# A change to a kernel

A Trainium2 kernel in raw Bass. Each change is traced through the code before it is run; then its result is given, and at the end why.

## The inputs

From the reference program:

~~~python
D_MODEL = 2048
BATCH = 1
SEQ = 256
DEPTH = 2
N_MIXERS = 2
N_HEADS = 16
HEAD_DIM = D_MODEL // N_HEADS
D_FF = 4 * D_MODEL
CONV_WIDTH = 3
Q_BLOCK = 128
N_ATTN_LAYERS = (DEPTH + 1) // 2
N_CONV_LAYERS = DEPTH // 2
N_MOD = 6
DEEPNORM_ALPHA = (2.0 * DEPTH) ** 0.25
DEEPNORM_BETA = (8.0 * DEPTH) ** -0.25
LN_EPS = 1e-5
MOD_INIT_SCALE = 0.1
kernel_name = "hybrid_stickbreak_shortconv_deepnorm_adaln"
_drawn_inputs = setup_inputs
def setup_inputs(seed: int = 0) -> dict:
    key = jax.random.key(seed)
    ks = jax.random.split(key, 20)
    d, f = D_MODEL, D_FF
    nrm = jax.random.normal
    x = nrm(ks[0], (BATCH, SEQ, d), jnp.float32)
    c = nrm(ks[1], (BATCH, d), jnp.float32)
    mod_w = nrm(ks[2], (DEPTH, d, N_MOD * d), jnp.float32) * (d ** -0.5) * MOD_INIT_SCALE
    mod_b = nrm(ks[3], (DEPTH, N_MOD * d), jnp.float32) * 0.01
    ln_g = 1.0 + 0.02 * nrm(ks[4], (DEPTH, 2, d), jnp.float32)
    ln_b = 0.02 * nrm(ks[5], (DEPTH, 2, d), jnp.float32)
    v_col_scale = jnp.concatenate([jnp.ones((2 * d,), jnp.float32),
                                   jnp.full((d,), DEEPNORM_BETA, jnp.float32)])
    attn_w_qkv = nrm(ks[6], (N_ATTN_LAYERS, d, 3 * d), jnp.float32) * (d ** -0.5) * v_col_scale
    attn_w_o = nrm(ks[7], (N_ATTN_LAYERS, d, d), jnp.float32) * (d ** -0.5) * DEEPNORM_BETA
    conv_w_in = nrm(ks[8], (N_CONV_LAYERS, d, 3 * d), jnp.float32) * (d ** -0.5)
    conv_w = nrm(ks[9], (N_CONV_LAYERS, CONV_WIDTH, d), jnp.float32) * (CONV_WIDTH ** -0.5)
    conv_b = nrm(ks[10], (N_CONV_LAYERS, d), jnp.float32) * 0.01
    conv_w_out = nrm(ks[11], (N_CONV_LAYERS, d, d), jnp.float32) * (d ** -0.5) * DEEPNORM_BETA
    mlp_w1 = nrm(ks[12], (DEPTH, d, f), jnp.float32) * (d ** -0.5) * DEEPNORM_BETA
    mlp_b1 = nrm(ks[13], (DEPTH, f), jnp.float32) * 0.01
    mlp_w2 = nrm(ks[14], (DEPTH, f, d), jnp.float32) * (f ** -0.5) * DEEPNORM_BETA
    mlp_b2 = nrm(ks[15], (DEPTH, d), jnp.float32) * 0.01
    return {"x": x, "c": c, "mod_w": mod_w, "mod_b": mod_b, "ln_g": ln_g, "ln_b": ln_b,
            "attn_w_qkv": attn_w_qkv, "attn_w_o": attn_w_o,
            "conv_w_in": conv_w_in, "conv_w": conv_w, "conv_b": conv_b, "conv_w_out": conv_w_out,
            "mlp_w1": mlp_w1, "mlp_b1": mlp_b1, "mlp_w2": mlp_w2, "mlp_b2": mlp_b2}
def setup_inputs(seed=0):
    import zlib
    import numpy as np
    out = dict(_drawn_inputs(seed))
    spreads = {}
    factors = {'mod_b': 5.646, 'conv_b': 8.0, 'mlp_b1': 8.0, 'mlp_b2': 5.372}
    for name, (base, spread) in spreads.items():
        noise = np.random.default_rng([zlib.crc32(name.encode()), seed]).standard_normal(out[name].shape)
        drawn = base * np.exp(spread * noise) if base else spread * noise
        out[name] = __import__('jax').numpy.asarray(drawn.astype(out[name].dtype))
    for name, factor in factors.items():
        out[name] = (out[name] * factor).astype(out[name].dtype)
    return out
~~~

## The kernel

This version passes the check below. Parts that the changes do not touch are left out, as marked.

~~~python
from contextlib import ExitStack
import numpy as np
import concourse.bass as bass
from concourse import mybir
F32 = mybir.dt.float32
F32R = mybir.dt.float32r
ALU = mybir.AluOpType
ACT = mybir.ActivationFunctionType
P = 128
CREDIT_RAW = 8
CREDIT_SPLIT = 4
CREDIT_BANKS = 2
# ... lines 13 to 15 left out
def build_trunk(nc, x, c, mod_w, mod_b, ln_g, ln_b, attn_w_qkv, attn_w_o,
                conv_w_in, conv_w, conv_b, conv_w_out, mlp_w1, mlp_b1, mlp_w2, mlp_b2, out):
    _, T, D = x.shape
    DEPTH = mod_w.shape[0]
    FF = mlp_w1.shape[2]
    KT = D // P
    TT = T // P
    HEADS = KT
    GC = 512
    GT = GC // P
    NCH = 8
    CK = KT // NCH
    NG = D // GC
    FC = FF // D
# ... lines 30 to 34 left out
    ZSCALE = float(P) ** -0.5
    LNS = 2 * DEPTH
    assert DEPTH == 2 and T == 2 * P and KT == 16 and conv_w.shape[1] == 3
# ... lines 38 to 50 left out
    QUARTERS = KT // GT
    PART_CH = GT // CK
    QK, QKV = 2 * NG, 3 * NG
# ... lines 54 to 57 left out
    CHUNKS = [(v, jj) for v, (_, _, jjs) in enumerate(VISITS) for jj in jjs]
    LAST_CHUNK = {v: n for n, (v, _) in enumerate(CHUNKS)}
    N_VISITS = len(VISITS)
    QC = QKV * PART_CH
# ... lines 62 to 64 left out
    MODT = UNITS * KT
    RING = 5
    WIDE = 2 * GC
    WT = WIDE // P
    HALVES = D // WIDE
    UNIT_ORDER = [GATE_M, SHIFT_F, SCALE_F, GATE_F, UNITS + SHIFT_M, UNITS + SCALE_M, UNITS + SHIFT_F,
                  UNITS + GATE_M, UNITS + SCALE_F, UNITS + GATE_F]
    GATES = [GATE_M, GATE_F, UNITS + GATE_M, UNITS + GATE_F]
    STARTS = QUARTERS + 1
# ... lines 74 to 79 stand in the diff
    def unit_of(b):
        return UNIT_ORDER[(b - STARTS) // HALVES], (b - STARTS) % HALVES
    def block_of(unit, half=HALVES - 1):
        return STARTS + HALVES * UNIT_ORDER.index(unit) + half
    def is_gate(b):
        return b >= STARTS and unit_of(b)[0] in GATES
    def previous_gate(b):
        return max(i for i in range(b) if is_gate(i))
    def gates_split(b):
        return sum(is_gate(i) for i in range(b + 1))
    def reduced(b):
        return sum(not is_gate(i) for i in range(2, b + 1))
# ... lines 92 to 104 stand in the diff
    TILES_FIRST = START_TILES
    X_LOAD, X_TURN = 9, 14
    HEAD_TILES = {s: 1 for s in range(3, 16) if s != 13} | {16: 2, 17: 2, 18: 2, 19: 2}
    N_HEAD_TILES = sum(HEAD_TILES.values())
    SCORES_AT = {N_O - 10: 0, N_O - 7: 1, N_O - 2: 2}
# ... lines 110 to 116 left out
    def start_tile(n):
        return PAIRS + (n - 1) * PAIRS // (LEADING - 1)
# ... lines 119 to 160 left out
    with ctx:
        def sb(name, shape, dt=F32):
            return ctx.enter_context(nc.sbuf_tensor(name, shape, dt))
        def sem(name):
            return ctx.enter_context(nc.semaphore(name))
        with ExitStack() as early:
            q_t = early.enter_context(nc.sbuf_tensor("q_t", [P, KT, T], F32))
            k_t = early.enter_context(nc.sbuf_tensor("k_t", [P, KT, T], F32))
            v_tok = early.enter_context(nc.sbuf_tensor("v_tok", [P, TT, D], F32))
            early.enter_context(nc.sbuf_tensor("under_res", [P, TT, D], F32))
        with ExitStack() as early:
            early.enter_context(nc.sbuf_tensor("under_hid", [P, 2, KT, T], F32R))
            spare_high = early.enter_context(nc.sbuf_tensor("spare_high", [P, SPARES, CK, GC], F32R))
            spare_low = early.enter_context(nc.sbuf_tensor("spare_low", [P, SPARES, CK, GC], F32R))
        hid_high = sb("hid_high", [P, KT, T], F32R)
        hid_low = sb("hid_low", [P, KT, T], F32R)
        y = sb("y", [P, KT, T])
        res = sb("res", [P, TT, D])
        h_high = sb("h_high", [P, KT, T], F32R)
        h_low = sb("h_low", [P, KT, T], F32R)
        raw = sb("raw", [P, NCH, CK, GC])
        w_high = sb("w_high", [P, SLOTS, CK, GC], F32R)
        w_low = sb("w_low", [P, SLOTS, CK, GC], F32R)
        mod_raw = sb("mod_raw", [P, RING, WIDE])
        mod_acc = sb("mod_acc", [P, 2, WIDE])
        gate_row = sb("gate_row", [P, D])
        stage = sb("stage", [P, 2, GT, T])
        with ExitStack() as before_tails:
            masked = before_tails.enter_context(nc.sbuf_tensor("masked", [P, P], F32R))
        gated = sb("gated", [P, GT, T + 2])
        ZC = T + P
# ... lines 192 to 194 left out
        gate_high = sb("gate_high", [P, WIDE], F32R)
        with ExitStack() as before_heads:
            gate_low = before_heads.enter_context(nc.sbuf_tensor("gate_low", [P, WIDE], F32R))
# ... lines 198 to 200 left out
        mod = sb("mod", [P, DEPTH * MODT])
        cond = sb("cond", [P, 2, KT])
# ... lines 203 to 205 left out
        ones = sb("ones", [P, P], F32R)
# ... lines 207 to 209 left out
        sums = sb("sums", [P, WT])
        moments = sb("moments", [P, TT, 2])
        roots = sb("roots", [P, TT, 3])
        SC1, A_, B_ = range(3)
        BY_PE = 2
# ... lines 215 to 220 stand in the diff
        gate_ps = [bank[4], bank[7]]
        def turned_sums(b):
            return bank[4], bank[1 if b == HEADS_BLOCK else 7]
        c_ps = bank[5][:, 0:KT]
        def start_ps(v):
            return bank[2 * (v % 2)], bank[2 * (v % 2) + 1]
        def x_in_ps(k):
            return bank[5 + k % GT // 2][:, T * (k % 2):T * (k % 2 + 1)]
        def h0_pieces(b):
            if b == 0:
                return [(slice(k, k + 1), stage[:, 0, k:k + 1]) for k in range(GT // 2)]
            return [(start_tiles(b), stage[:, 0, GT // 2:GT] if b == 1 else stage[:, (b - 1) % 2])]
        H0_PIECES = [sum(len(h0_pieces(i)) for i in range(b + 1)) for b in range(STARTS)]
        LEAD = 3
        STEPS = HEADS + 3
        MASK = 2.0 ** 100
        c_in = sem("c_in")
        c_turned = sem("c_turned")
        small_in = sem("small_in")
        x_in = sem("x_in")
        gate_in = sem("gate_in")
        rows_in = sem("rows_in")
        y_in = sem("y_in")
        consts = sem("consts")
        raw_in = [sem(f"raw_in{j}") for j in range(NCH)]
        mod_in = [sem(f"mod_in{r}") for r in range(RING)]
        raw_used = sem("raw_used")
        high_done = sem("high_done")
        chunk_mult = sem("chunk_mult")
        banks_free = sem("banks_free")
        parts_out = sem("parts_out")
        post_done = sem("post_done")
        rows_done = sem("rows_done")
        half_mult = sem("half_mult")
        rows_turned = sem("rows_turned")
        pads = sem("pads")
# ... lines 257 to 262 stand in the diff
        mod_reduced = sem("mod_reduced")
        mod_done = sem("mod_done")
        gate_done = sem("gate_done")
        turned = sem("turned")
        turned_out = sem("turned_out")
        cond_act = sem("cond_act")
        cond_dve = sem("cond_dve")
        coefs = sem("coefs")
        h_act = sem("h_act")
        h0_high = sem("h0_high")
        h0_done = sem("h0_done")
# ... lines 274 to 307 left out
        mod_rows_flat = mod_raw[:, :, :].rearrange("p r n -> p (r n)")
        g_last, b_last = mod_rows_flat[:, 0:D], mod_rows_flat[:, D:2 * D]
# ... lines 310 to 328 left out
        def chunk_slots(n):
            if n // NCH == END and n % NCH < SLOTS:
                halves = [t[:, :, :].rearrange("p k t -> p (k t)").rearrange("p (s c n) -> p s c n", s=SLOTS, c=CK)
                          for t in (h_high, h_low)]
# ... lines 333 to 339 left out
        scaled = flat(gated[:, :, :])[:, 0:TT * GC].rearrange("p (t n) -> p t n", t=TT)
        feat = stage[:, 1]
        def turned_h(q):
            return sig_rows[:, q * GC:(q + 1) * GC].rearrange("p (m t) -> p m t", m=GT)
        def cols(g):
            return slice(g * GC, (g + 1) * GC)
        def toks(t):
            return slice(t * P, (t + 1) * P)
        block = ctx.enter_context(nc.Block())
        @block.sync
        def _(sp_):
            mod_units = mod_rows[0].rearrange("p k (u n) -> p k u n", n=D)
            def weights(w):
                if w < W_MLP[0]:
                    return wo_rows, 0, (w - W_O) * GC
                if W_CIN <= w < W_COUT:
                    n, g = divmod(w - W_CIN, NG)
                    return cin_rows, 0, (1, 2, 0)[n] * D + g * GC
                if W_COUT <= w < W_MLP[1]:
                    return cout_rows, 0, (w - W_COUT) * GC
                layer = int(w >= W_MLP[1])
                f, g = divmod(w - W_MLP[layer], 2 * NG)
                if g < NG:
                    return w1_rows[layer], 0, f * D + g * GC
                return w2_rows[layer], f * KT, (g - NG) * GC
            def load_chunk(n):
                if n < N_O:
                    v, jj = CHUNKS[n]
                    r, g, _ = VISITS[v]
                    k = r * GT + CK * jj
                    src = qkv_rows[:, k:k + CK, g * GC:(g + 1) * GC]
                else:
                    rows, k0, col = weights(n // NCH)
                    k = k0 + CK * (n % NCH)
                    src = rows[:, k:k + CK, col:col + GC]
                sp_.wait_ge(raw_used, n + 1)
                sp_.dma_start(raw[:, n % NCH, :, :], src).then_inc(raw_in[n % NCH], 16)
            def load_tiles(i0, i1):
                for i in range(i0, i1):
# ... lines 379 to 384 stand in the diff
                        for a in range(2):
                            sp_.dma_start(mod_raw[:, i % RING, a * GC:(a + 1) * GC].rearrange("p (u n) -> p u n", u=2),
                                          mod_units[:, 2 * pair + a, 0:2, part_cols]).then_inc(mod_in[i % RING], 16)
                    elif b < QUARTERS:
                        sp_.dma_start(mod_raw[:, i % RING, :].rearrange("p (a n) -> p a n", a=2),
                                      mod_units[:, k, 0:2, b * GC:(b + 1) * GC]).then_inc(mod_in[i % RING], 16)
                    else:
                        unit, half = unit_of(b + 1)
                        col = unit % UNITS * D + half * WIDE
# ... lines 394 to 405 stand in the diff
                if n == X_LOAD:
                    sp_.dma_start(res[:, :, GC:D], x_rows[:, :, GC:D]).then_inc(x_in, 16)
                m = n - 1 if n < QC - 1 else n - AHEAD
                if FIRST_STEP <= m and (n < QC - 1 or n >= QC - 2 + AHEAD):
                    load_tiles(TILE_AT[m], TILE_AT[m] + TILES_OF[m])
            heads0 = TILE_AT[N_HEADS] - N_HEAD_TILES
            for i in range(AHEAD):
                load_chunk(N_HEADS + AHEAD + i)
                load_tiles(heads0 + i * N_HEAD_TILES // AHEAD, heads0 + (i + 1) * N_HEAD_TILES // AHEAD)
            load_tiles(TILE_AT[N_HEADS], TILE_AT[N_HEADS + AHEAD])
            for n in range(N_HEADS + 2 * AHEAD, N_CHUNKS):
                load_chunk(n)
                load_tiles(TILE_AT[n - AHEAD], TILE_AT[n - AHEAD + 1])
            o_rows = out[0].rearrange("(t p) d -> p t d", p=P)
            for t in range(TT):
                for q in range(NG):
                    if t == TT - 1 and q < BY_PE:
                        sp_.wait_ge(out_copied, q + 1)
                    else:
                        sp_.wait_ge(out_done, NG * t + q + 1 - (BY_PE if t == TT - 1 else 0))
                    sp_.dma_start(o_rows[:, t, cols(q)], res[:, t, cols(q)]).then_inc(out_dma, 16)
            sp_.wait_ge(out_dma, 16 * NG * TT)
        @block.gpsimd
        def _(pool):
# ... lines 430 to 432 left out
            pool.memset(ones[:].bitcast(F32), 1.0).then_inc(consts, 1)
# ... lines 434 to 447 left out
            def coefficients(n):
# ... lines 449 to 455 left out
                step(pool.tensor_scalar(k[:, SC1], mod[:, sc:sc + KT], 1.0, 1.0, ALU.add, ALU.mult))
                step(pool.tensor_tensor(k[:, A_], k[:, SC1], g, ALU.mult))
                step(pool.tensor_tensor(k[:, B_], k[:, SC1], b, ALU.mult))
                step(pool.tensor_tensor(k[:, B_], k[:, B_], mod[:, sh:sh + KT], ALU.add))
# ... lines 460 to 468 left out
        def _(act):
            batches = [
                [mod_b[0].rearrange("(k p) -> k p", p=P)],
                [mod_b[1].rearrange("(k p) -> k p", p=P)],
                [ln_g.rearrange("i j (k p) -> (i j k) p", p=P), ln_b.rearrange("i j (k p) -> (i j k) p", p=P)],
                [conv_w.rearrange("i w (k p) -> (i w k) p", p=P), conv_b.rearrange("i (k p) -> (i k) p", p=P)],
                [mlp_b1.rearrange("i (k p) -> (i k) p", p=P)],
# ... lines 476 to 490 stand in the diff
            def load_gate(n):
                unit = GATES[n]
                col = unit % UNITS * D
                act.dma_start(gate_row[:, :], mod_b[unit // UNITS, col:col + D].partition_broadcast(P)
# ... lines 495 to 500 left out
            def load_later(n, g):
                if g == 1:
                    load_gate(n + 1)
                elif n % 2 == 0 and g > 1:
                    load_y(n // 2, g - 2)
            def high(n):
                if n in GATE_AT:
                    b = GATE_AT[n]
                    act.wait_ge(mod_chain, block_chained(b))
                    if gates_split(b) > 1:
                        act.wait_ge(mod_sums, previous_gate(b) + 1)
                    act.activation(gate_high[:, :], mod_acc[:, b % 2, :], ACT.Copy).then_inc(gate_upper, 1)
# ... lines 513 to 523 left out
            def soft_log(s):
# ... lines 525 to 530 left out
                act.activation(e, e, ACT.Exp, scale=-1.0).then_inc(att_act, 1)
                act.wait_ge(att_act, 2 * s + 2)
                act.activation(e, e, ACT.Ln, bias=1.0).then_inc(att_l, 1)
            def visit_banks(v):
                r, g, _ = VISITS[v]
                if g >= QK:
                    rows = v_tok[:, :, cols(g - QK)]
                    return [(start_ps(v)[t][:, :], rows[:, t, :]) for t in range(TT)]
                rows = flat((q_t, k_t)[g // NG][:, g % NG * GT:(g % NG + 1) * GT, :])
                return [(start_ps(v)[b][:, :], rows[:, b * 2 * T:(b + 1) * 2 * T]) for b in range(2)]
            def take_out(v):
                act.wait_ge(chunk_mult, LAST_CHUNK[v] + 1 + CREDIT_SPLIT)
                r, g, _ = VISITS[v]
                for src, dst in visit_banks(v):
                    ins = act.activation(dst, src, ACT.Copy,
                                         scale=ZSCALE if r == QUARTERS - 1 and g < NG else 1.0)
                ins.then_inc(parts_out if goes_on(v + 2) else banks_free, 1)
            def put_back(v):
                act.wait_ge(parts_out, sum(goes_on(u) for u in range(2, v + 1)))
                for dst, src in visit_banks(v):
                    ins = act.activation(dst, src, ACT.Copy)
# ... lines 552 to 558 stand in the diff
                                       scale=coef0[:, t:t + 1], bias=mod[:, t:t + 1]).then_inc(h_act, 1)
                    act.wait_ge(h_act, ks.stop)
                    act.activation(h_high[:, ks, :], rows, ACT.Copy).then_inc(h0_high, 1)
            def attend(a):
                act.wait_ge(att_cum, a + 1)
                if a >= 3:
                    act.wait_ge(att_o, a - 2)
                act.activation(probs[:, a % 3, :], z_ps[a][:, 0:ZC], ACT.Exp).then_inc(att_a, 1)
# ... lines 567 to 569 left out
            for n in range(1, N_O + SLOTS):
# ... lines 571 to 582 left out
                if n % QC == QC - 1 and n // QC + 1 < QUARTERS:
                    make_h0(n // QC + 2)
                if n == QC:
                    load_gate(0)
            def empty(par, dst):
                act.activation(dst(0), bank[2 * par][:, :], ACT.Copy)
                act.activation(dst(1), bank[2 * par + 1][:, :], ACT.Copy).then_inc(banks_free, 1)
            def copy_rows(par, dst):
                act.activation(dst[:, 0, :], bank[2 * par][:, :], ACT.Copy)
                act.activation(dst[:, 1, :], bank[2 * par + 1][:, :], ACT.Copy).then_inc(rows_done, 1)
            def output_high(o):
                act.wait_ge(att_o, o + 1)
                act.activation(h_high[:, o, :], o_ps[o % 2], ACT.Copy).then_inc(att_hi, 1)
# ... lines 596 to 603 left out
            def make_h(n, t, q):
# ... lines 605 to 608 left out
                elif n:
                    act.wait_ge(h_done, h_lows(n - 1, 1, q))
                for m in range(GT):
                    k = q * GT + m
                    ins = act.activation(turned_h(q)[:, m, :], x_ps[i % NG][:, m * P:(m + 1) * P], ACT.Identity,
                                         scale=coef[:, n, A_, k:k + 1], bias=coef[:, n, B_, k:k + 1])
                ins.then_inc(x_free, 1)
            def make_h_high(n, t, q):
                act.wait_ge(x_free, (n * TT + t) * NG + q + 1)
                act.activation(h_high[:, q * GT:(q + 1) * GT, toks(t)], turned_h(q), ACT.Copy).then_inc(h_high_done, 1)
# ... lines 619 to 621 left out
            def root(n, t):
# ... lines 623 to 627 left out
                act.activation(r, r, ACT.Exp, scale=-0.5).then_inc(root_act, 1)
            def tail(n, before=None):
                w0 = W_TAIL[n]
                for g in range(NG - 1):
                    highs(w0 + g, None if g else before)
                    if n == LNS - 1 and g == 0:
                        act.wait_ge(mod_chain, block_chained(N_BLOCKS - 1))
# ... lines 635 to 666 left out
            def turned_hidden(layer, f, g):
# ... lines 668 to 671 left out
                for m in range(GT):
                    at = f * KT + g * GT + b1 + m
                    ins = act.activation(feat[:, m, :], bank[2 * (g % 2) + m // 2][:, T * (m % 2):T * (m % 2 + 1)],
                                         ACT.Relu, bias=vec[:, at:at + 1])
                ins.then_inc(banks_free, 1)
                act.wait_ge(banks_free, w + BANK0 + CREDIT_BANKS + 1)
# ... lines 678 to 712 left out
            act.activation(root_diag, ident[:], ACT.Identity, scale=roots[:, t, 1:2]).then_inc(diag_done, 1)
            for q in range(BY_PE):
                act.wait_ge(out_mult, q + 1)
                act.activation(res[:, t, cols(q)], bank[4 + q][:, :], ACT.Copy).then_inc(out_copied, 1)
        @block.vector
        def _(dve):
            dve.nop().then_inc(raw_used, CREDIT_RAW)
            dve.nop().then_inc(post_done, CREDIT_STAGE)
            dve.wait_ge(cond_act, 1)
            dve.tensor_scalar(cond[:, 0, :], cond[:, 0, :], 1.0, None, ALU.add).then_inc(cond_dve, 1)
            dve.wait_ge(cond_dve, 1)
            dve.reciprocal(cond[:, 0, :], cond[:, 0, :]).then_inc(cond_dve, 1)
            dve.wait_ge(cond_dve, 2)
            dve.tensor_tensor(cond[:, 1, :], cond[:, 0, :], c_ps, ALU.mult).then_inc(cond_dve, 1)
            dve.wait_ge(cond_dve, 3)
            def add_tiles(i0, i1):
                for i in range(i0, i1):
# ... lines 730 to 735 stand in the diff
                        for a in range(2):
                            k = 2 * pair + a
                            if pair == 0:
                                dve.tensor_scalar(sums[a], rows[:, a * GC:(a + 1) * GC], cond[:, 1, k:k + 1], None,
                                                  ALU.mult).then_inc(mod_chain, 1)
                            else:
                                dve.wait_ge(mod_chain, chained(i - 1) - 1 + a)
                                dve.scalar_tensor_tensor(out=sums[a], in0=rows[:, a * GC:(a + 1) * GC],
                                                         scalar=cond[:, 1, k:k + 1], in1=sums[a],
                                                         op0=ALU.mult, op1=ALU.add).then_inc(mod_chain, 1)
                        if pair == PAIRS - 1:
                            dve.wait_ge(mod_chain, chained(i))
                            dve.tensor_tensor(sums[0], sums[0], sums[1], ALU.add).then_inc(mod_chain, 1)
                        continue
                    acc = mod_acc[:, (b + 1) % 2, :]
                    if k == 0:
                        dve.tensor_scalar(acc, rows, cond[:, 1, k:k + 1], None, ALU.mult).then_inc(mod_chain, 1)
                    else:
                        dve.wait_ge(mod_chain, chained(i - 1))
                        dve.scalar_tensor_tensor(out=acc, in0=rows, scalar=cond[:, 1, k:k + 1], in1=acc,
                                                 op0=ALU.mult, op1=ALU.add).then_inc(mod_chain, 1)
            def write_block(b):
                dve.wait_ge(mod_sums, b + 1)
                if not is_gate(b) and b > 1:
                    for i, ps in enumerate(turned_sums(b)):
                        dve.tensor_reduce(sums[:, i * GT:(i + 1) * GT], ps[:, :].rearrange("p (m n) -> p m n", m=GT),
                                          mybir.AxisListType.X, ALU.add).then_inc(mod_reduced, 1)
                    dve.wait_ge(mod_reduced, 2 * reduced(b))
                if b < STARTS:
                    ks = start_tiles(b)
                    n = ks.stop - ks.start
# ... lines 767 to 773 stand in the diff
                                      ).then_inc(cond_dve, 1)
                    return
                unit, half = unit_of(b)
                if is_gate(b):
                    dve.wait_ge(gate_in, 16 * (GATES.index(unit) + 1))
                    for i in range(2):
                        row = gate_row[:, half * WIDE + i * GC:half * WIDE + (i + 1) * GC]
                        dve.tensor_tensor(row, row, gate_ps[i][:, :], ALU.add).then_inc(gate_done, 1)
                    return
                t = unit * KT + half * WT
                dve.tensor_tensor(mod[:, t:t + WT], sums[:, 0:WT], vec[:, V_MODB + t:V_MODB + t + WT],
                                  ALU.add).then_inc(mod_done, 1)
            def low_h0(b):
                pieces = h0_pieces(b)
                for i, (ks, rows) in enumerate(pieces):
                    dve.wait_ge(h0_high, H0_PIECES[b] - len(pieces) + i + 1)
                    dve.tensor_tensor(h_low[:, ks, :], rows, h_high[:, ks, :].bitcast(F32), ALU.subtract
                                      ).then_inc(h0_done, 1)
# ... lines 792 to 795 left out
            def step(n):
                low(n)
                if n in GATE_AT:
                    b = GATE_AT[n]
                    dve.wait_ge(gate_upper, gates_split(b))
                    dve.tensor_tensor(gate_low[:, :], mod_acc[:, b % 2, :], gate_high[:, :].bitcast(F32), ALU.subtract
# ... lines 802 to 805 left out
                if n % QC == QC - 1 and n // QC + 1 < QUARTERS:
                    low_h0(n // QC + 2)
# ... lines 808 to 816 left out
            add_tiles(0, PAIRS)
# ... lines 818 to 823 left out
            add_tiles(start_tile(LEADING), START_TILES)
# ... lines 825 to 828 left out
            def softplus(s):
# ... lines 830 to 832 left out
                dve.scalar_tensor_tensor(out=sp[s % 3], in0=z_ps[s][:, 0:ZC], scalar=0.0,
                                         in1=soft[s % 2], op0=ALU.max, op1=ALU.add).then_inc(att_sp, 1)
# ... lines 835 to 839 left out
            for s in range(LEAD, STEPS + 1):
# ... lines 841 to 843 left out
                if o >= 0:
                    dve.wait_ge(att_hi, o + 1)
                    dve.tensor_tensor(h_low[:, o, :], o_ps[o % 2], h_high[:, o, :].bitcast(F32),
# ... lines 847 to 851 left out
            def take(n, g, t):
# ... lines 853 to 858 left out
                ins = dve.scalar_tensor_tensor(out=scaled[:, t, :], in0=gate_row[:, cols(g)], scalar=1.0,
                                               in1=bank[2 * (g % 2) + t][:, :], op0=ALU.add, op1=ALU.mult)
# ... lines 861 to 863 left out
                else:
                    ins.then_inc(banks_free, 1)
                    dve.wait_ge(banks_free, BANK0 + CREDIT_BANKS + w + 1)
                rows = res[:, t, cols(g)]
# ... lines 868 to 874 left out
                dve.bn_stats(stats[:, t, g, :], rows).then_inc(ln_stat, 1)
# ... lines 876 to 886 left out
            def newton(n, t):
# ... lines 888 to 893 left out
                dve.tensor_scalar(a, a, -0.5, 1.5, ALU.mult, ALU.add).then_inc(ln_chain, 1)
                dve.wait_ge(ln_chain, first + 4)
                dve.tensor_tensor(r, r, a, ALU.mult).then_inc(ln_chain, 1)
                dve.wait_ge(ln_chain, first + 5)
            def normalise(n, t, q):
                dve.tensor_scalar(res[:, t, cols(q)], res[:, t, cols(q)], moments[:, t, 0:1], roots[:, t, 1:2],
                                  ALU.subtract, ALU.mult).then_inc(xn_done, 1)
# ... lines 901 to 905 left out
            def residual(n, i):
                rows = res[:, i // HALVES % TT, i % HALVES * WIDE:(i % HALVES + 1) * WIDE]
                part = slice(i % HALVES * WIDE, (i % HALVES + 1) * WIDE)
# ... lines 909 to 960 left out
            def gather(layer, g):
                n = 2 * layer + 1
                dve.wait_ge(gate_done, 2 * HALVES * (n + 1))
                for t in range(TT):
                    rows = res[:, t, cols(g)]
                    dve.scalar_tensor_tensor(out=scaled[:, t, :], in0=gate_row[:, cols(g)], scalar=1.0,
                                             in1=y_tok[:, t, cols(g)], op0=ALU.add, op1=ALU.mult
                                             ).then_inc(pre_tmp, 1)
                    dve.wait_ge(pre_tmp, (layer * NG + g) * TT + t + 1)
                    dve.scalar_tensor_tensor(out=rows, in0=rows, scalar=ALPHA, in1=scaled[:, t, :],
                                             op0=ALU.mult, op1=ALU.add)
# ... lines 972 to 979 left out
            def down_group(layer, f, g):
# ... lines 981 to 984 left out
                for t in range(TT):
                    yt = y_tok[:, t, cols(g)]
                    ins = dve.tensor_tensor(yt, yt, bank[2 * (g % 2) + t][:, :], ALU.add)
                ins.then_inc(banks_free, 1)
# ... lines 989 to 997 left out
            def turned_conv(i):
# ... lines 999 to 1001 left out
                dve.wait_ge(banks_free, w + BANK0 + CREDIT_BANKS + 1)
                if i > NG:
                    dve.wait_ge(post_done, CREDIT_STAGE + S_CONV + i - NG)
                if i >= 2 * NG:
                    hg = hid_high[:, g * GT:(g + 1) * GT, :]
                    dve.tensor_tensor(feat, feat, y[:, g * GT:(g + 1) * GT, :], ALU.mult).then_inc(conv_c, 1)
# ... lines 1008 to 1015 left out
                dve.tensor_tensor(gated[:, :, 2:T + 2], feat, y[:, g * GT:(g + 1) * GT, :], ALU.mult
                                  ).then_inc(conv_step, 1)
                steps_ = 1 + 2 * GT
                for tap in (2, 1, 0):
                    for m in range(GT):
# ... lines 1021 to 1023 left out
                        src = gated[:, m, tap:tap + T]
                        dve.wait_ge(conv_step, g * steps_ + (1 if tap == 2 else 1 + (1 - tap) * GT + m + 1))
                        if tap == 2:
                            dve.tensor_scalar(yt, src, vec[:, at:at + 1], vec[:, cb:cb + 1], ALU.mult,
                                              ALU.add).then_inc(conv_step, 1)
                        else:
                            ins = dve.scalar_tensor_tensor(out=yt, in0=src, scalar=vec[:, at:at + 1], in1=yt,
                                                           op0=ALU.mult, op1=ALU.add)
# ... lines 1032 to 1041 left out
            for t in range(TT):
# ... lines 1043 to 1046 left out
                for q in range(NG):
                    rows = res[:, t, cols(q)]
                    dve.scalar_tensor_tensor(out=rows, in0=rows, scalar=mean, in1=g_last[:, cols(q)],
                                             op0=ALU.subtract, op1=ALU.mult).then_inc(out_mean, 1)
                    if q == 0:
                        newton(n, t)
                    if t == TT - 1 and q < BY_PE:
                        continue
                    dve.wait_ge(out_mean, t * NG + q + 1)
                    dve.scalar_tensor_tensor(out=rows, in0=rows, scalar=r, in1=b_last[:, cols(q)],
                                             op0=ALU.mult, op1=ALU.add).then_inc(out_done, 1)
        @block.tensor
        def _(pe):
            pe.nop().then_inc(chunk_mult, CREDIT_SPLIT)
# ... lines 1061 to 1084 stand in the diff
                    dst = dsts[m // 2][:, T * (m % 2):T * (m % 2 + 1)]
                    pe.matmul(dst, wh[:, c], h_high[:, k, :], start=first and m % 2 == 0, stop=False,
                              skip_group_check=True)
# ... lines 1088 to 1093 stand in the diff
                pe.matmul(dst, high[:, k, c], wh, start=first, stop=False, skip_group_check=True)
                pe.matmul(dst, high[:, k, c], wl, start=False, stop=False, skip_group_check=True)
                return pe.matmul(dst, low[:, k, c], wh, start=False, stop=last, skip_group_check=True)
            def turn(u, par, rows):
                pe.wait_ge(rows_done, u + 1)
                for m in range(GT):
                    for t in range(TT):
                        at = T * (m % 2) + P * t
                        ins = pe.transpose(bank[2 * par + m // 2][:, at:at + P], rows[:, t, m * P:(m + 1) * P],
                                           ident[:])
                ins.then_inc(rows_turned, 1)
            def sum_mod(b):
                acc = mod_acc[:, b % 2, :]
                if is_gate(b):
                    pe.wait_ge(gate_split, gates_split(b))
                else:
                    pe.wait_ge(mod_chain, block_chained(b))
                if is_gate(b):
                    for i in range(2):
                        pe.matmul(gate_ps[i][:, :], ones[:], gate_high[:, cols(i)], start=True, stop=False)
                        ins = pe.matmul(gate_ps[i][:, :], ones[:], gate_low[:, cols(i)], start=False, stop=True)
                elif b > 1:
                    for t in range(WT):
# ... lines 1117 to 1125 stand in the diff
                    sum_mod(SUMS_AFTER[n])
            pe.wait_ge(consts, 8)
            def scores(s):
                z = z_ps[s]
                if s == HEADS - 1:
                    pe.wait_ge(mod_reduced, 2 * reduced(HEADS_BLOCK))
                elif s >= 4:
                    pe.wait_ge(att_a, s - 3)
                pe.matmul(z[:, 0:T], k_t[:, s, 0:P], q_t[:, s, :], start=True, stop=False,
                          skip_group_check=True)
                pe.matmul(z[:, T:ZC], k_t[:, s, P:T], q_t[:, s, P:T], start=False, stop=False,
                          skip_group_check=True)
                pe.matmul(z[:, 0:ZC].rearrange("p (b q) -> p b q", b=3)[:, 0:3:2, :], masked[:],
                          neg_tri[:].unsqueeze(1).broadcast_to([P, 2, P]), start=False, stop=True,
                          skip_group_check=True).then_inc(att_z, 1)
            def sums(a):
                z, m = z_ps[a], sp[a % 3]
                pe.wait_ge(att_sp, a + 1)
                pe.matmul(z[:, 0:T], neg_tri[:].bitcast(F32), m[:, 0:T], start=False, stop=False, skip_group_check=True)
                pe.matmul(z[:, P:T], neg_ones[:], m[:, T:ZC], start=False, stop=False, skip_group_check=True)
                pe.matmul(z[:, T:ZC], neg_tri[:].bitcast(F32), m[:, T:ZC], start=False, stop=True,
                          skip_group_check=True).then_inc(att_cum, 1)
            def output(o):
                dst = o_ps[o % 2]
                if o == 0:
                    pe.wait_ge(banks_free, BANK0 + CREDIT_BANKS + W_O)
# ... lines 1152 to 1154 left out
                pe.matmul(dst, v_tok[:, 0, o * P:(o + 1) * P], probs[:, o % 3, 0:T],
                          start=True, stop=False, skip_group_check=True)
                pe.matmul(dst[:, P:T], v_tok[:, 1, o * P:(o + 1) * P], probs[:, o % 3, T:ZC],
                          start=False, stop=True, skip_group_check=True).then_inc(att_o, 1)
            sum_mod(0)
            for n, (v, jj) in enumerate(CHUNKS):
                r, g, jjs = VISITS[v]
                if jj == jjs[0]:
                    pe.wait_ge(banks_free, v + 1)
                pe.wait_ge(raw_used, CREDIT_RAW + n + 1)
# ... lines 1165 to 1184 stand in the diff
                        pe.wait_ge(mod_reduced, 2 * reduced(HEADS_BLOCK - 1))
                    scores(SCORES_AT[n])
            pe.wait_ge(banks_free, BANK0 + CREDIT_BANKS + W_O - 1)
            def chunk(w, par, j, tiles, high, low):
                pe.wait_ge(raw_used, w * NCH + CREDIT_RAW + j + 1)
                wh, wl = chunk_slots(w * NCH + j)
                for kk in range(CK):
                    for t in tiles:
                        k = CK * j + kk
                        ins = token_row(par, t, k, wh[:, kk, :], wl[:, kk, :], high, low, k == 0, k == KT - 1)
                return ins
            def group(w, par, high, low, ready=None, hook=None, hook_at=TURN_AFTER):
                pe.wait_ge(banks_free, w + BANK0 + 1)
# ... lines 1198 to 1204 left out
            def last_group(n, par, high, low, ready=None):
                w = W_TAIL[n] + NG - 1
                pe.wait_ge(banks_free, w + BANK0 + 1)
# ... lines 1208 to 1222 left out
            def turn_xn(n, t, parts):
                for q in parts:
# ... lines 1225 to 1228 left out
                    for m in range(GT):
                        at = (q * GT + m) * P
                        ins = pe.transpose(x_ps[i % NG][:, m * P:(m + 1) * P], res[:, t, at:at + P], ident[:])
                    ins.then_inc(xn_turned, 1)
            def first_group(n):
                w = W_TAIL[n] + NG
                pe.wait_ge(banks_free, w + BANK0 + 1)
                for t in range(TT):
                    for j in range(SLOTS):
                        pe.wait_ge(h_done, h_lows(n, t, j * CK // GT))
                        ins = chunk(w, 0, j, (t,), h_high, h_low)
                        if t:
                            ins.then_inc(chunk_mult, 1)
                        elif j == SLOTS - 2:
                            turn_xn(n, 1, range(NG))
                for j in range(SLOTS, NCH):
                    pe.wait_ge(h_done, h_lows(n, 1, j * CK // GT))
                    chunk(w, 0, j, range(TT), h_high, h_low).then_inc(chunk_mult, 1)
                    sum_after(w * NCH + j)
            def heads(s):
                if s < HEADS:
                    scores(s)
                if s < HEADS + 2:
                    sums(s - 2)
# ... lines 1253 to 1270 left out
            def mlp(layer):
                w0, s0, u0 = W_MLP[layer], S_MLP[layer], U_MLP[layer]
                for f in range(FC):
                    wf, sf, uf = w0 + f * (2 * NG), s0 + f * NG, u0 + f * NG
                    for g in range(NG):
                        if f or g:
                            group(wf + g, g % 2, h_high, h_low, None,
# ... lines 1278 to 1318 left out
~~~

## The check

Each version is built for the chip and then run in the instruction-level simulator with its race detector on. The run must end, and the outputs must be finite and agree with the reference within bounds. A version can fail by a data race, a semaphore race, a deadlock, NaN or inf, wrong values, a read of memory that it has not written, or a refusal by the build. The simulator fills memory that was never written with NaN and refuses most reads of bytes that still belong to an earlier tile.

## Change 1, to the kernel above

~~~diff
--- before.py
+++ after.py
@@ -74,6 +74,7 @@
     N_BLOCKS = STARTS + HALVES * len(UNIT_ORDER)
     PAIRS = KT // 2
     START_TILES = 2 * PAIRS
+    FIRST_OPS = PAIRS
     PART_OPS = 2 * PAIRS + 1
     def start_tiles(b):
         return slice(b * GT // 2, (b + 1) * GT // 2) if b < 2 else slice((b - 1) * GT, b * GT)
@@ -92,13 +93,15 @@
     def mods_written(b):
         return 2 * STARTS + sum(not is_gate(i) for i in range(STARTS, b + 1))
     def chained(i):
+        if i < PAIRS:
+            return i + 1
         if i < START_TILES:
-            return i // PAIRS * PART_OPS + 2 * (i % PAIRS + 1)
-        return 2 * PART_OPS + i - START_TILES + 1
+            return FIRST_OPS + 2 * (i - PAIRS + 1)
+        return FIRST_OPS + PART_OPS + i - START_TILES + 1
     def tile_loaded(i):
         return 16 * sum(2 if s < START_TILES else 1 for s in range(i % RING, i + 1, RING))
     def block_chained(b):
-        return PART_OPS * (b + 1) if b < 2 else chained(KT * b - 1)
+        return FIRST_OPS + PART_OPS * b if b < 2 else chained(KT * b - 1)
     AHEAD = 4
     N_O, N_HEADS, N_MLP0 = W_O * NCH, W_O * NCH + SLOTS, W_MLP[0] * NCH
     FIRST_STEP = LEADING
@@ -215,6 +218,7 @@
         root_diag = stage[:, 0, 0, 0:P]
         bank = [ctx.enter_context(nc.psum_tensor(f"bank{i}", [P, 512], F32)) for i in range(8)]
         mod_ps = bank[4]
+        start_sums = mod_ps[:, :].rearrange("p (t n) -> p t n", t=GT)[:, :, 0]
         z_ps = [bank[(5, 6, 7, 0)[s % 4]] for s in range(HEADS - 1)] + [bank[4]]
         o_ps = [bank[2][:, 0:T], bank[3][:, 0:T]]
         x_ps = [bank[5], bank[6], bank[7], bank[4]]
@@ -257,6 +261,7 @@
         hidden_high = sem("hidden_high")
         squared = sem("squared")
         mod_chain = sem("mod_chain")
+        mod_direct = sem("mod_direct")
         gate_upper = sem("gate_upper")
         gate_split = sem("gate_split")
         mod_sums = sem("mod_sums")
@@ -379,6 +384,8 @@
                     b, k = divmod(i, KT)
                     if i >= RING:
                         sp_.wait_ge(mod_chain, chained(i - RING))
+                        if i - RING < PAIRS:
+                            sp_.wait_ge(mod_direct, i - RING + 1)
                     if b == 0:
                         part, pair = divmod(i, PAIRS)
                         part_cols = slice(part * GC // 2, (part + 1) * GC // 2)
@@ -394,12 +401,15 @@
                         sp_.dma_start(mod_raw[:, i % RING, :], mod_rows[unit // UNITS][:, k, col:col + WIDE]
                                       ).then_inc(mod_in[i % RING], 16)
             x_rows = x[0].rearrange("(t p) d -> p t d", p=P)
-            load_tiles(0, PAIRS)
-            sp_.dma_start(res[:, :, 0:GC], x_rows[:, :, 0:GC]).then_inc(x_in, 16)
+            load_tiles(0, PAIRS - 1)
+            sp_.dma_start(res[:, :, 0:GC // 2], x_rows[:, :, 0:GC // 2]).then_inc(x_in, 16)
+            load_tiles(PAIRS - 1, PAIRS)
             load_chunk(0)
             for n in range(1, LEADING):
                 load_tiles(start_tile(n), start_tile(n + 1))
                 load_chunk(n)
+                if n == 1:
+                    sp_.dma_start(res[:, :, GC // 2:GC], x_rows[:, :, GC // 2:GC]).then_inc(x_in, 16)
             load_tiles(start_tile(LEADING), START_TILES)
             for n in range(FIRST_STEP, N_HEADS + AHEAD):
                 load_chunk(n)
@@ -476,15 +486,15 @@
             ]
             act.dma_start(vrow[0:KT, 0, :], c.rearrange("b (k p) -> (b k) p", p=P)).then_inc(c_in, 16)
             act.preload_act_table_set("natural_log_exp_and_others")
+            act.nop().then_inc(banks_free, CREDIT_BANKS)
+            act.wait_ge(c_turned, 1)
+            act.activation(cond[:, 0, :], c_ps, ACT.Exp, scale=-1.0).then_inc(cond_act, 1)
             for b, parts in enumerate(batches):
                 row = 0 if b else KT
                 for part in parts:
                     n = part.shape[0]
                     act.dma_start(vrow[row:row + n, b, :], part).then_inc(small_in, 16)
                     row += n
-            act.nop().then_inc(banks_free, CREDIT_BANKS)
-            act.wait_ge(c_turned, 1)
-            act.activation(cond[:, 0, :], c_ps, ACT.Exp, scale=-1.0).then_inc(cond_act, 1)
             act.wait_ge(turned, 5)
             act.activation(vec[:, 0:V_CW], bank[7][:, 0:V_CW], ACT.Copy).then_inc(turned_out, 1)
             act.activation(vec[:, V_CW:V_ALL], bank[6][:, 0:V_ALL - V_CW], ACT.Copy).then_inc(turned_out, 1)
@@ -552,7 +562,7 @@
                 ins.then_inc(banks_free, 1)
             def make_h0(b):
                 act.wait_ge(cond_dve, b + 4)
-                act.wait_ge(turned, 5 + max(b, 1))
+                act.wait_ge(turned, 6 + b)
                 for ks, rows in h0_pieces(b):
                     for t in range(ks.start, ks.stop):
                         act.activation(rows[:, t - ks.start, :], x_in_ps(t), ACT.Identity,
@@ -730,6 +740,15 @@
                     b, k = divmod(i, KT)
                     rows = mod_raw[:, i % RING, :]
                     dve.wait_ge(mod_in[i % RING], tile_loaded(i))
+                    if i < PAIRS:
+                        rows, acc, k = rows[:, GC:WIDE], mod_acc[:, 0, 0:GC], 2 * i + 1
+                        if i == 0:
+                            dve.tensor_scalar(acc, rows, cond[:, 1, k:k + 1], None, ALU.mult).then_inc(mod_chain, 1)
+                        else:
+                            dve.wait_ge(mod_chain, chained(i - 1))
+                            dve.scalar_tensor_tensor(out=acc, in0=rows, scalar=cond[:, 1, k:k + 1], in1=acc,
+                                                     op0=ALU.mult, op1=ALU.add).then_inc(mod_chain, 1)
+                        continue
                     if b == 0:
                         part, pair = divmod(i, PAIRS)
                         sums = [mod_acc[:, part, 0:GC], mod_acc[:, part, GC:WIDE]]
@@ -767,7 +786,7 @@
                     dve.wait_ge(turned_out, 2)
                     for part, unit in ((0, SHIFT_M), (1, SCALE_M)):
                         t = unit * KT + ks.start
-                        dve.tensor_tensor(mod[:, t:t + n], (sums if b > 1 else mod_ps)[:, n * part:n * (part + 1)],
+                        dve.tensor_tensor(mod[:, t:t + n], (sums if b > 1 else start_sums)[:, n * part:n * (part + 1)],
                                           vec[:, V_MODB + t:V_MODB + t + n], ALU.add).then_inc(mod_done, 1)
                     dve.wait_ge(mod_done, 2 * (b + 1))
                     dve.tensor_scalar(coef0[:, ks], mod[:, t:t + n], 1.0, 1.0, ALU.add, ALU.mult
@@ -1061,24 +1080,36 @@
             pe.wait_ge(consts, 5)
             pe.wait_ge(c_in, 16)
             pe.transpose(c_ps, vrow[0:KT, 0, :], ident[0:KT, 0:KT]).then_inc(c_turned, 1)
+            def direct(i):
+                pe.wait_ge(mod_in[i % RING], tile_loaded(i))
+                for t in range(GT):
+                    ins = pe.matmul(mod_ps[:, t * P:(t + 1) * P], mod_raw[:, i % RING, t * P:(t + 1) * P],
+                                    cond[:, 1, 2 * i:2 * i + 1].broadcast_to([P, P]), start=i == 0 and t == 0,
+                                    stop=False, skip_group_check=True)
+                ins.then_inc(mod_direct, 1)
+            pe.wait_ge(cond_dve, 3)
+            for i in range(PAIRS // 2):
+                direct(i)
             pe.wait_ge(small_in, 16 * 7)
             rows = [KT + MODT, MODT, 2 * LNS * KT, 4 * KT, DEPTH * FF // P]
             at = [0, KT + MODT, V_LNG, 0, V_B1 - V_CW]
             for b, n in enumerate(rows):
                 dst = bank[7 if b < 3 else 6]
                 pe.transpose(dst[:, at[b]:at[b] + n], vrow[0:n, b, :], ident[0:n, 0:n]).then_inc(turned, 1)
-            def turn_x(q):
-                pe.wait_ge(x_in, 32 if q else 16)
-                if q:
-                    pe.wait_ge(h0_high, H0_PIECES[q])
+            def turn_x(b):
+                pe.wait_ge(x_in, 16 * min(b + 1, 3))
+                if b > 1:
+                    pe.wait_ge(h0_high, H0_PIECES[b - 1])
                 else:
-                    pe.wait_ge(cond_dve, 3)
                     pe.wait_ge(turned_out, 2)
-                for k in range(GT * q, GT * (q + 1)):
+                for k in range(start_tiles(b).start, start_tiles(b).stop):
                     for t in range(TT):
                         ins = pe.transpose(x_in_ps(k)[:, toks(t)], res[:, t, k * P:(k + 1) * P], ident[:])
                 ins.then_inc(turned, 1)
+            for i in range(PAIRS // 2, PAIRS - 1):
+                direct(i)
             turn_x(0)
+            direct(PAIRS - 1)
             def feature_row(dsts, k, wh, wl, first, last):
                 for m in range(GT):
                     c = slice(m * P, (m + 1) * P)
@@ -1088,6 +1119,22 @@
                     pe.matmul(dst, wh[:, c], h_low[:, k, :], start=False, stop=False, skip_group_check=True)
                     ins = pe.matmul(dst, wl[:, c], h_high[:, k, :], start=False, stop=last,
                                     skip_group_check=True)
+                return ins
+            def first_row(dsts, k, wh, wl):
+                def part(m):
+                    return dsts[m // 2][:, T * (m % 2):T * (m % 2 + 1)], slice(m * P, (m + 1) * P)
+                pe.wait_ge(h0_high, k + 1)
+                for m in range(GT):
+                    dst, c = part(m)
+                    pe.matmul(dst, wh[:, c], h_high[:, k, :], start=k == 0 and m % 2 == 0, stop=False,
+                              skip_group_check=True)
+                for m in range(GT):
+                    dst, c = part(m)
+                    pe.matmul(dst, wl[:, c], h_high[:, k, :], start=False, stop=False, skip_group_check=True)
+                pe.wait_ge(h0_done, k + 1)
+                for m in range(GT):
+                    dst, c = part(m)
+                    ins = pe.matmul(dst, wh[:, c], h_low[:, k, :], start=False, stop=False, skip_group_check=True)
                 return ins
             def token_row(par, t, k, wh, wl, high, low, first, last):
                 dst, c = bank[2 * par + t][:, :], slice(t * P, (t + 1) * P)
@@ -1117,9 +1164,9 @@
                         dst = turned_sums(b)[t // GT][:, t % GT * P:(t % GT + 1) * P]
                         ins = pe.transpose(dst, acc[:, t * P:(t + 1) * P], ident[:])
                 else:
-                    for t in range(WT // 2):
-                        ins = pe.matmul(mod_ps[:, t:t + 1], acc[:, t * P:(t + 1) * P], ones[:, 0:1].bitcast(F32),
-                                        start=True, stop=True)
+                    for t in range(GT):
+                        ins = pe.matmul(mod_ps[:, t * P:(t + 1) * P], acc[:, t * P:(t + 1) * P], ones[:].bitcast(F32),
+                                        start=b == 1 and t == 0, stop=True, skip_group_check=True)
                 ins.then_inc(mod_sums, 1)
             def sum_after(n):
                 if n in SUMS_AFTER:
@@ -1165,20 +1212,25 @@
                 wh, wl = w_high[:, n % SLOTS], w_low[:, n % SLOTS]
                 for kk in range(CK):
                     k = CK * jj + kk
-                    pe.wait_ge(h0_done, k + 1 if r == 0 and jj == 0 else H0_PIECES[r + 1])
+                    if n:
+                        pe.wait_ge(h0_done, k + 1 if r == 0 and jj == 0 else H0_PIECES[r + 1])
                     begins, ends = r == 0 and k == 0, k == GT - 1
-                    if g < QK:
+                    if n == 0:
+                        ins = first_row(start_ps(v), k, wh[:, kk, :], wl[:, kk, :])
+                    elif g < QK:
                         ins = feature_row(start_ps(v), r * GT + k, wh[:, kk, :], wl[:, kk, :], begins, ends)
                     else:
                         for t in range(TT):
                             ins = token_row(v % 2, t, r * GT + k, wh[:, kk, :], wl[:, kk, :], h_high, h_low,
                                             begins, ends)
                 ins.then_inc(chunk_mult, 1)
+                if n == 1:
+                    turn_x(1)
                 if n == LEADING - 2:
                     sum_mod(1)
                 sum_after(n)
                 if n % QC == X_TURN and n // QC + 1 < QUARTERS:
-                    turn_x(n // QC + 1)
+                    turn_x(n // QC + 2)
                 if n in SCORES_AT:
                     if SCORES_AT[n] == LEAD - 1:
                         sums(0)
~~~

### Trace

1. Hunks, in order.
 - `FIRST_OPS = PAIRS`: a new constant, 8.
 - `chained`, `block_chained`: new `mod_chain` counts.
 - `start_sums`: a strided view of bank 4.
 - `mod_direct`: a new semaphore.
 - `load_tiles`: an extra `mod_direct` wait before reuse of a `mod_raw` slot.
 - Sync: the first x load becomes two DMAs into `res` columns 0:256 and 256:512, both incrementing `x_in`.
 - ACT: the `banks_free` credit and the Exp move ahead of the small DMAs. `make_h0` waits `turned` at `6 + b`.
 - DVE: tiles 0 to 7 use only the odd k. `write_block` reads `start_sums`.
 - PE: `direct`, `turn_x` per block, `first_row`, `sum_mod` for b < 2 with 128-wide outputs, chunk loop calls.

2. Counts. PAIRS = 8, START_TILES = 16, PART_OPS = 17, RING = 5. Tiles 0 to 7 give one op each, so `chained(0)` = 1, `chained(7)` = 8 = `block_chained(0)`. Tile 8 gives two ops: 8 + 2 = 10. Tile 15 gives 24, the final add gives 25 = `block_chained(1)`. Tile 16: 8 + 17 + 1 = 26. In tile 9, `chained(i - 1) - 1 + a` is 9 and 10, the two ops of tile 8. All counts agree.

3. Does the split of work cover each k once? Tile i holds k = 2i in columns 0:512 and k = 2i + 1 in 512:1024. `direct` multiplies `mod_raw[:, i % RING, t * P:(t + 1) * P]` by `cond[:, 1, 2 * i:2 * i + 1]`. DVE takes `rows[:, GC:WIDE]` with `k = 2 * i + 1`. Each k is covered once. `sum_mod(0)` waits `mod_chain` 8 and reads only `acc` columns 0:512, all written.

4. Bank 4 bits. `direct(0)` has `start` only at t = 0. The Trainium skill's PSUM page says this clears the whole bank's bits, so t = 1 to 3 overwrite and later trips add. `sum_mod(0)` has no start (`b == 1 and t == 0`) and adds the odd half after every `direct` in PE order. `sum_mod(1)` starts at t = 0 and overwrites the rest. Every output column n of slice t holds the same sum, so `[:, :, 0]` gives four values: t = 0, 1 shift, t = 2, 3 scale. `n * part` with n = 2 picks them properly. Operands are 128 x 128 fp32 within one bank: legal.

5. Slot reuse. Tile 5 overwrites slot 0 after `chained(0)` = 1 and `mod_direct` 1; tile 12 waits `chained(7)` = 8 and `mod_direct` 8. Both readers are covered. The `mod_in` wait of 32 cannot be met by tile 5, since tile 5 is issued after both readers finish.

6. Deadlock at the start? PE transposes c, then waits `cond_dve` 3. That needs Exp, which waits only `c_turned`. `direct(0)` to `direct(3)` need tiles 0 to 3, issued without waits. The seven small DMAs follow Exp on ACT with no PE need. `direct(4)` to `direct(6)` need tiles 4 to 6, which wait `mod_direct` at most 2. `turn_x(0)` needs the first x DMA, issued after tile 6. `direct(7)` needs tile 7, which waits `mod_direct` 3. No cycle.

7. `turned` and the x banks. Five row transposes, then `turn_x(b)` leaves 6 + b, matching `make_h0`. Tiles 0, 1 sit in bank 5; tiles 2, 3 in bank 6. `turn_x(1)` therefore writes another bank than `make_h0(0)` reads, and `turned_out` 2 closes the old row data in bank 6. `turn_x(2)` waits `H0_PIECES[1]` = 3 before refilling both. At n % QC = 14 the calls are 2, 3, 4. Closed.

8. `first_row`. k = 0 and 1; `h0_high` k + 1 and `h0_done` k + 1 match the two pieces of block 0. Starts at k = 0, m = 0 and 2 clear each bank once. The weights are ready by `raw_used` at `CREDIT_RAW + n + 1`. `turn_x(1)` after n = 1 precedes or shares the trip of `sum_mod(1)` for LEADING of 3 or more, and `make_h0(1)` already needs `sum_mod(1)` through `cond_dve` 5, so no new cycle.

9. `x_in`. Is the wait of 16 met only by the first DMA? `turn_x(0)` executes `pe.wait_ge(x_in, 16 * min(b + 1, 3))`, that is 16, then reads `res[:, t, 0:256]`. The second DMA, also `.then_inc(x_in, 16)`, is issued at n = 1. Between them the sync queue runs tile 7 (`mod_chain` 3, `mod_direct` 3), `load_chunk(0)` (`raw_used` 1, inside the credit of 8), tiles `start_tile(1)` = 8 up to `start_tile(2)`, and `load_chunk(1)`.
 LEADING's definition is left out. With LEADING = 3, `start_tile(2)` = 12, and the last tile, 11, waits `chained(6)` = 7 and `mod_direct` 7. Larger LEADING loads fewer tiles.

10. Does any of those waits imply that the first x DMA has landed? `direct(6)`, which gives `mod_direct` 7, stands before `turn_x(0)` in PE order:
 `for i in range(PAIRS // 2, PAIRS - 1): direct(i)` then `turn_x(0)`.
 DVE's first seven ops need only tiles and `cond`. So none depends on x. Only `direct(7)`, after `turn_x(0)`, would, and it is first required by tile 12. Tile 12 lies before the second x DMA only if `start_tile(2)` is at least 13, meaning 8 // (LEADING - 1) of 5 or more, LEADING = 2. That would put `sum_mod(1)` at n = 0 and make the spreading formula pointless; it is unlikely, though not printed.

11. Consequence. Both x DMAs can be in flight on `x_in` while PE waits for 16. The skill's DMA page says completion is not FIFO per issuing engine and that two in-flight DMAs sharing one semaphore can fill an earlier threshold. So 16 can be reached by the second DMA's increments, with columns 0:256 not fully landed. Being on the same sync queue does not order them.

12. Was this present before? The second x load stood at n = `X_LOAD` = 9, behind `raw_used` 10, which needs two DVE chunk splits past the credit. Where those stand against `low_h0(0)` is left out, so the old ordering cannot be shown from print, but nothing as early as n = 1 existed. The other printed semaphores use one slot each (`raw_in`, `mod_in`) or wait for the whole total (`small_in` 16 * 7, `out_dma`). The new wait of 32 against the third DMA at n = 9 raises the same question, depending on unseen lines.

13. Remaining: `write_block(0)` reading bank 4 against `sum_mod(1)`'s overwrite rests on the DVE order around `mod_chain` 25, with lines 818 to 823 left out; the waits keep their form. The Exp move changes no producer of `c_ps`.

14. Weighing. The arithmetic, PSUM bits, slot reuse and start-up order close. What stays open is `x_in`: a wait of 16 that either of two unordered DMAs can meet, reached near the beginning. The race detector is expected to report it as a semaphore race. Doubt remains over LEADING and over whether the checker treats same-queue DMAs as ordered.

Verdict before the run: it fails with a semaphore race (chance of passing: 36 in 100).

### Result

The version failed with a semaphore race.

~~~text
SemaphoreRace: PE (I-9902) waits for semaphore $103 x_in >= 16, which can be met by SP (I-70) (incremented it to 16) and also by SP (I-83) (incremented it to 32): on hardware the wait may pass after either.
~~~

## Trying a fix

Steps 9 to 11 found it: PE I-9902 is the `turn_x(0)` wait `x_in >= 16`, SP I-70 the first x load, I-83 the second. Step 12's suspect, 32 against the third load, is mended too: the second load gets its own semaphore, and `x_in` again totals 32.

~~~diff
--- before.py
+++ after.py
@@ -243,4 +243,5 @@
         small_in = sem("small_in")
         x_in = sem("x_in")
+        x_mid = sem("x_mid")
         gate_in = sem("gate_in")
         rows_in = sem("rows_in")
@@ -410,5 +411,5 @@
                 load_chunk(n)
                 if n == 1:
-                    sp_.dma_start(res[:, :, GC // 2:GC], x_rows[:, :, GC // 2:GC]).then_inc(x_in, 16)
+                    sp_.dma_start(res[:, :, GC // 2:GC], x_rows[:, :, GC // 2:GC]).then_inc(x_mid, 16)
             load_tiles(start_tile(LEADING), START_TILES)
             for n in range(FIRST_STEP, N_HEADS + AHEAD):
@@ -1098,5 +1099,8 @@
                 pe.transpose(dst[:, at[b]:at[b] + n], vrow[0:n, b, :], ident[0:n, 0:n]).then_inc(turned, 1)
             def turn_x(b):
-                pe.wait_ge(x_in, 16 * min(b + 1, 3))
+                if b == 1:
+                    pe.wait_ge(x_mid, 16)
+                else:
+                    pe.wait_ge(x_in, 32 if b else 16)
                 if b > 1:
                     pe.wait_ge(h0_high, H0_PIECES[b - 1])
~~~

`x_mid` has one producer. The third load follows tile 12, whose `mod_direct` wait of 8 needs `direct(7)`, after the `turn_x(0)` wait in PE order; so its increment of `x_in` comes after that wait, and 32 counts both loads. `turn_x(2)` and later read only columns from 512 on. One more semaphore is a small risk. Left-out DVE and ACT orders, such as the reuse of bank 4, could still hide a second fault; passing is likely. Chance of passing: 84 in 100.

The patched version passed the check.

The run confirms that the split load passes with `x_mid` counting the middle load; the version was not run on a chip. The patch cures the fault: `x_mid` has one producer, and the third load's increment of `x_in` comes after the wait of 16 through `direct(7)`. It gives up none of the split and costs one semaphore. Whether the old wait of 32 raced is untested, since the first message does not name it.

## Why change 1 failed

The rule is that a partial count proves a particular DMA only if the next DMA on that semaphore is ordered after the wait, or after the increments that the wait counts. The Trainium skill's DMA page says that issue order on one queue gives neither. Before the change the next load stood at n = 9; what ordered it rests on left-out lines. On a chip PE could transpose stale `res` bytes by the same page; not run.

The trace in hindsight. The trace's verdict was right; steps 9 to 11 decided it.

One step is too broad. Step 12 says that the other printed semaphores "use one slot each" or "wait for the whole total", but the printed `dve.wait_ge(gate_in, 16 * (GATES.index(unit) + 1))` waits for running totals, so `gate_in` fits neither; the verdict does not rest on it.

Step 9 had to assume LEADING, which is left out, and step 10 called 2 unlikely; the result settles that the issue order leaves the pair open. Step 12's doubt about the wait of 32 against the load at n = 9 stays unsettled for the failing version; in the patched version `turn_x(1)` no longer waits on a shared semaphore, and the later wait of 32 is the whole total. Step 13 rests on left-out lines; the patched version keeps the printed lines that it names and passed the check.

To carry over. When a load is split into several DMAs that keep one semaphore, check for each partial threshold whether every increment that its wait does not count is ordered after the wait, or after the increments that the wait counts; otherwise add that order, wait for the whole total, or give the DMA that is not ordered its own semaphore.
